# A change to a kernel

A Trainium2 kernel in raw Bass. Each change is traced through the code before it is run; then its result is given, and at the end why.

## The inputs

From the reference program:

~~~python
D_MODEL = 1024
BATCH = 1
SEQ = 512
DEPTH = 2
RG_WIDTH = 1024
RG_BLOCKS = 16
RG_BLOCK_DIM = RG_WIDTH // RG_BLOCKS
CONV_WIDTH = 4
RG_C = 8.0
SB_HEADS = 8
SB_HEAD_DIM = 64
SB_WIDTH = SB_HEADS * SB_HEAD_DIM
FOX_HEADS = 8
FOX_HEAD_DIM = 64
FOX_WIDTH = FOX_HEADS * FOX_HEAD_DIM
N_BRANCHES = 3
D_FF = 2816
Q_BLOCK = 128
N_SUBLAYERS = 3
EPS = 1e-6
IN_SIZES = (RG_WIDTH, RG_WIDTH, 3 * SB_WIDTH, 3 * FOX_WIDTH, FOX_HEADS, N_BRANCHES * D_MODEL)
N_IN = sum(IN_SIZES)
kernel_name = "hybrid_rglru_stickbreak_fox_macaron_adaln"
_drawn_inputs = setup_inputs
def setup_inputs(seed: int = 0) -> dict:
    key = jax.random.key(seed)
    ks = jax.random.split(key, 32)
    f32 = jnp.float32
    L, D = DEPTH, D_MODEL
    def nrm(k, shape, fan_in, mult=1.0):
        return jax.random.normal(k, shape, f32) * (mult * fan_in ** -0.5)
    def gain(k, shape):
        return 1.0 + 0.01 * jax.random.normal(k, shape, f32)
    def small(k, shape):
        return 0.01 * jax.random.normal(k, shape, f32)
    a_c = jax.random.uniform(ks[12], (L, RG_WIDTH), f32, 0.9, 0.999)
    a = a_c ** (1.0 / RG_C)
    rg_lam = jnp.log(a) - jnp.log1p(-a)
    return {
        "x": jax.random.normal(ks[0], (BATCH, SEQ, D), f32),
        "c": jax.random.normal(ks[1], (BATCH, D), f32),
        "ffn1_norm": gain(ks[2], (L, D)),
        "ffn1_w1": nrm(ks[3], (L, D, D_FF), D),
        "ffn1_w3": nrm(ks[4], (L, D, D_FF), D),
        "ffn1_w2": nrm(ks[5], (L, D_FF, D), D_FF),
        "mix_norm": gain(ks[6], (L, D)),
        "w_in": nrm(ks[7], (L, D, N_IN), D),
        "conv_w": nrm(ks[8], (L, CONV_WIDTH, RG_WIDTH), CONV_WIDTH),
        "conv_b": small(ks[9], (L, RG_WIDTH)),
        "rg_wa": nrm(ks[10], (L, RG_BLOCKS, RG_BLOCK_DIM, RG_BLOCK_DIM), RG_BLOCK_DIM),
        "rg_ba": small(ks[11], (L, RG_WIDTH)),
        "rg_wx": nrm(ks[13], (L, RG_BLOCKS, RG_BLOCK_DIM, RG_BLOCK_DIM), RG_BLOCK_DIM),
        "rg_bx": small(ks[14], (L, RG_WIDTH)),
        "rg_lam": rg_lam,
        "fox_bf": jax.random.uniform(ks[15], (L, FOX_HEADS), f32, 2.0, 5.0),
        "merge_b": small(ks[16], (L, N_BRANCHES * D)),
        "w_rg": nrm(ks[17], (L, RG_WIDTH, D), RG_WIDTH),
        "w_sb": nrm(ks[18], (L, SB_WIDTH, D), SB_WIDTH),
        "w_fox": nrm(ks[19], (L, FOX_WIDTH, D), FOX_WIDTH),
        "w_o": nrm(ks[20], (L, D, D), D),
        "ffn2_norm": gain(ks[21], (L, D)),
        "ffn2_w1": nrm(ks[22], (L, D, D_FF), D),
        "ffn2_w3": nrm(ks[23], (L, D, D_FF), D),
        "ffn2_w2": nrm(ks[24], (L, D_FF, D), D_FF),
        "ada_w": nrm(ks[25], (L, D, N_SUBLAYERS * 3 * D), D, 0.1),
        "ada_b": small(ks[26], (L, N_SUBLAYERS * 3 * D)),
        "final_norm": gain(ks[27], (D,)),
        "final_ada_w": nrm(ks[28], (D, 2 * D), D, 0.1),
        "final_ada_b": small(ks[29], (2 * D,)),
    }
def setup_inputs(seed=0):
    import zlib
    import numpy as np
    out = dict(_drawn_inputs(seed))
    spreads = {}
    factors = {'ffn1_norm': 8.0,
     'mix_norm': 7.141,
     'rg_ba': 40.046,
     'rg_bx': 32.16,
     'merge_b': 25.251,
     'ffn2_norm': 27.759,
     'final_norm': 39.027,
     'final_ada_b': 4.052,
     'conv_b': 5.665}
    for name, (base, spread) in spreads.items():
        noise = np.random.default_rng([zlib.crc32(name.encode()), seed]).standard_normal(out[name].shape)
        drawn = base * np.exp(spread * noise) if base else spread * noise
        out[name] = __import__('jax').numpy.asarray(drawn.astype(out[name].dtype))
    for name, factor in factors.items():
        out[name] = (out[name] * factor).astype(out[name].dtype)
    return out
~~~

## The kernel

This version passes the check below. Parts that the changes do not touch are left out, as marked.

~~~python
from contextlib import ExitStack
import concourse.bass as bass
from concourse import mybir
F32 = mybir.dt.float32
F32R = mybir.dt.float32r
ALU = mybir.AluOpType
ACT = mybir.ActivationFunctionType
AX = mybir.AxisListType
P = 128
D = 1024
T = 512
DEPTH = 2
DFF = 2816
KD = D // P
KF = DFF // P
UB = 8
# ... lines 17 to 21 left out
HALF = (slice(0, T // 2), slice(T // 2, T))
NEG = -(2.0 ** 100)
FFN_UNITS = 2 * KF + KF * KD // UB
U_FFN = (0, FFN_UNITS + 88)
# ... lines 26 to 30 left out
UNITS = 2 * FFN_UNITS + 88
AHEAD = 3
RAW, RING = 2, 4
# ... lines 34 to 64 left out
V_CONVW = 96
V_CONVB, V_BA, V_BX, V_LAM = 128, 136, 144, 152
V_MERGEB = 160
# ... lines 68 to 89 left out
    def __init__(self, sem, per_layer, before=0):
        self.sem, self.per_layer, self.before = sem, per_layer, before
    def at(self, l, k):
        count = l * self.per_layer + (k + self.before)
        assert count > 0
        return count
def trunk(nc, w_units, ada_w, vecs, wf_in, wab, c_rows, x_in, out):
    with ExitStack() as ctx:
        def sb(name, shape, dt=F32):
            return ctx.enter_context(nc.sbuf_tensor(name, shape, dt))
        def sig(name, per_layer=0, before=0):
            return Signal(ctx.enter_context(nc.semaphore(name)), per_layer, before)
        x = sb("x", [P, KD, T])
        h_hi = sb("h_hi", [P, KD, T], F32R)
        h_lo = sb("h_lo", [P, KD, T], F32R)
        raw = [sb(f"raw{i}", [P, UB, P]) for i in range(RAW)]
        w_base = nc.sbuf_base
        w_hi = [sb(f"w_hi{i}", [P, UB, P], F32R) for i in range(RING)]
        w_lo = [sb(f"w_lo{i}", [P, UB, P], F32R) for i in range(RING)]
# ... lines 109 to 117 left out
        mod = sb("mod", [P, 72])
        nscale = sb("nscale", [P, 3, KD])
        gatec = sb("gatec", [P, KD])
# ... lines 121 to 135 left out
        def at(name, offset, shape, dt=F32):
            size = 4
            for s in shape[1:]:
                size *= s
            assert offset + size <= ARENA, (name, offset + size)
            return nc.alloc_sbuf_tensor_at(name, shape, dt, offset=base + offset)
# ... lines 142 to 144 left out
        tmp = [at(f"tmp{i}", 98304 + 2048 * i, [P, T]) for i in range(4)]
# ... lines 146 to 159 left out
        part = at("part", 49152, [P, KD, T])
# ... lines 161 to 189 left out
        bank = [ctx.enter_context(nc.psum_tensor(f"bank{i}", [P, T], F32))[:, :] for i in range(4)]
        bank45 = ctx.enter_context(nc.psum_tensor("bank45", [P, 2 * T], F32))
# ... lines 192 to 200 left out
        raw_loaded = [sig(f"raw_loaded{i}", 16 * UNITS // RAW, -16) for i in range(RAW)]
# ... lines 202 to 210 left out
        unit_hi = sig("unit_hi", UNITS)
        unit_lo = sig("unit_lo", UNITS)
        unit_done = sig("unit_done", UNITS)
        ada_done = sig("ada_done", 72, 16)
        mod_set = sig("mod_set", 3)
        nscale_set = sig("nscale_set", 3)
        gate_set = sig("gate_set", 3)
        x_ready = sig("x_ready", 28)
        sq_ready = sig("sq_ready", 28)
        sqsum_ready = sig("sqsum_ready", 25)
        half_done = sig("half_done", 4)
        sumsq = sig("sumsq", 6)
# ... lines 223 to 229 stand in the diff
        g_ready = sig("g_ready", 2 * KF)
        gh_ready = sig("gh_ready", 2 * KF)
        gl_ready = sig("gl_ready", 2 * KF)
# ... lines 233 to 314 left out
        def _(sp):
            def load_unit(l, u):
# ... lines 317 to 319 left out
                sp.dma_start(raw[u % RAW][:, :, :], w_units[l * UNITS + u]).then_inc(raw_loaded[u % RAW].sem, 16)
# ... lines 321 to 369 left out
        def _(gp):
# ... lines 371 to 385 left out
            def lo(l, u):
                gp.wait_ge(unit_hi.sem, unit_hi.at(l, u + 1))
                s = u % RING
                nc.gpsimd.tensor_tensor(w_lo[s][:, :, :], raw[u % RAW][:, :, :], w_hi[s][:, :, :].bitcast(F32),
                                        ALU.subtract).then_inc(unit_lo.sem, 1)
            def wab_lo_part(l, c):
                gp.wait_ge(wabh.sem, wabh.at(l, c + 1))
                nc.gpsimd.tensor_tensor(wab_lo[c % 2][:, :, :], wab_raw[:, c, :, :],
                                        wab_hi[c % 2][:, :, :].bitcast(F32), ALU.subtract).then_inc(wabl.sem, 1)
            def first_lo(u):
# ... lines 396 to 398 left out
                nc.gpsimd.tensor_tensor(dst[:, :, :], src[:, :, :], hi[:, :, :].bitcast(F32),
                                        ALU.subtract).then_inc(unit_lo.sem, 1)
            def first_xr(k):
                if k >= 2:
                    gp.wait_ge(hf_0.sem, k - 1)
                nc.gpsimd.tensor_tensor(tmp[k % 2][:, :], x[:, k, :], rstd[:, :], ALU.mult).then_inc(xr_0.sem, 1)
# ... lines 405 to 424 left out
        def _(act):
            A = nc.scalar.activation
            def tick(l, u):
                n = u + AHEAD
                if l * UNITS + n >= DEPTH * UNITS:
                    return
                if l == 0 and n in EXTRA:
                    return
                slot = n % RAW
                act.wait_ge(raw_loaded[slot].sem, raw_loaded[slot].at(l, 16 * (n // RAW + 1)))
                act.wait_ge(unit_done.sem, unit_done.at(l, n - RING + 1))
                A(w_hi[n % RING][:, :, :], raw[slot][:, :, :], ACT.Copy).then_inc(unit_hi.sem, 1)
# ... lines 437 to 447 left out
            def first_h(k):
                shift, scale = mod[:, k:k + 1], nscale[:, 0, k:k + 1]
                act.wait_ge(ada_done.sem, G0 * k + 2)
                A(shift, shift, ACT.Identity, bias=vec[:, V_ADAB + k:V_ADAB + k + 1]).then_inc(mod_0.sem, 1)
                A(scale, mod[:, KD + k:KD + k + 1], ACT.Identity, bias=spc[:, 5, k:k + 1],
                  scale=vec[:, V_NORM1 + k:V_NORM1 + k + 1]).then_inc(mod_0.sem, 1)
# ... lines 454 to 457 left out
                A(h_hi[:, k, :], tmp[k % 2][:, :], ACT.Identity, bias=shift, scale=scale).then_inc(hh_0.sem, 1)
                if k >= 2:
                    act.wait_ge(hl_0.sem, k - 1)
                A(bank[6 + k % 2][:, :], tmp[k % 2][:, :], ACT.Identity, bias=shift, scale=scale).then_inc(hf_0.sem, 1)
            def square(l, m, n, h=None):
                cols = slice(0, T) if h is None else HALF[h]
                if m >= 0:
                    act.wait_ge(x_ready.sem, x_ready.at(l, X_AT(m, n, h)))
                if n >= 3:
                    act.wait_ge(sqsum_ready.sem, sqsum_ready.at(l, SQ_BASE[m] + n - 2))
                dst = sqsum if n == 0 else bank[RS] if n == KD - 1 and h == 0 else tmp[n % 2]
                A(dst[:, cols], x[:, n, cols], ACT.Square).then_inc(sq_ready.sem, 1)
            def norm(l, m, h):
                act.wait_ge(sumsq.sem, sumsq.at(l, 2 * m + h + 1))
                A(rstd[:, HALF[h]], bank[BS][:, HALF[h]], ACT.Ln, bias=eps_col[:, 0:1], scale=1.0 / D)\
                    .then_inc(ln_ready.sem, 1)
                act.wait_ge(ln_ready.sem, ln_ready.at(l, 2 * m + h + 1))
                A(bank[RS][:, HALF[h]], rstd[:, HALF[h]], ACT.Exp, scale=-0.5).then_inc(rstd_ready.sem, 1)
            def h_round(l, m, group, h, between={}):
                act.wait_ge(nscale_set.sem, nscale_set.at(l, m + 1))
# ... lines 478 to 490 stand in the diff
                u0 = U_FFN[s]
                for f in range(KF):
                    if f:
                        tick(l, u0 + 2 * f)
                    tick(l, u0 + 2 * f + 1)
# ... lines 496 to 500 left out
                    A(tmp[f % 2][:, :], bank[2 * (f % 2)][:, :], ACT.Silu).then_inc(silu_ready.sem, 1)
                tick(l, u0 + 2 * KF)
                g_round(l, s, KF - 1)
                u = 2 * KF + 1
                for n in range(KD - 1):
                    while u < 2 * KF + ((n + 1) * KF + UB - 1) // UB:
                        tick(l, u0 + u)
                        u += 1
                    square(l, 2 * s, n)
                nc.scalar.preload_act_table_set("natural_log_exp_and_others")
                square(l, 2 * s, KD - 1, 0)
                norm(l, 2 * s, 0)
                tick(l, u0 + FFN_UNITS - 2)
            def g_round(l, s, f):
                act.wait_ge(g_ready.sem, g_ready.at(l, s * KF + f + 1))
                A(g_hi[:, f, :], tmp[2 + f % 2][:, :], ACT.Copy).then_inc(gh_ready.sem, 1)
            def rg_1(l, c):
# ... lines 518 to 523 left out
                A(xa[c % 2][:, :], bank[2 * (c % 2)][:, :], ACT.Identity, bias=vec[:, V_CONVB + c:V_CONVB + c + 1],
                  scale=vec[:, V_CONVW + 24 + c:V_CONVW + 25 + c]).then_inc(xa0_ready.sem, 1)
# ... lines 526 to 535 left out
            def rg_2(l, c0, nxt):
# ... lines 537 to 539 left out
                for c in both:
                    s, b = c % 2, 4 + 2 * (c % 2)
                    act.wait_ge(unit_done.sem, unit_done.at(l, U_GATE0(c) + 1))
                    A(part[:, c, :], bank[2 * s + 1][:, :], ACT.Sigmoid,
                      bias=vec[:, V_MERGEB + c:V_MERGEB + c + 1]).then_inc(sg0_ready.sem, 1)
# ... lines 545 to 552 left out
                for c in both:
# ... lines 554 to 558 left out
                    A(gt[c % 2][:, :], gr[c % 2][:, :], ACT.Tanh, scale=pos_sp[:, c:c + 1]).then_inc(t_ready.sem, 1)
                nc.scalar.preload_act_table_set("natural_log_exp_and_others")
                for c in both:
                    act.wait_ge(t_ready.sem, t_ready.at(l, c + 1))
                    A(gr[c % 2][:, :], gr[c % 2][:, :], ACT.Exp, scale=neg_sp[:, c:c + 1]).then_inc(a_ready.sem, 1)
                if c0 == 0:
# ... lines 565 to 567 left out
                    A(fx_b[:, :], fx_b[:, :], ACT.Exp, scale=-1.0).then_inc(fx_act.sem, 1)
                    act.wait_ge(fx_act.sem, fx_act.at(l, 2))
                    A(fx_b[:, :], fx_b[:, :], ACT.Ln, bias=one_col[0:HEADS, 0:1]).then_inc(fx_act.sem, 1)
# ... lines 571 to 575 left out
            def q_round(l, p):
# ... lines 577 to 582 left out
                A(q_hi[:, :], bank[QKV_BANK(p, 0)][:, :], ACT.Copy, scale=HD ** -0.5).then_inc(qh.sem, 1)
# ... lines 584 to 607 left out
            def sb_1(l, p, e):
# ... lines 609 to 618 left out
                A(e_f[e][:, :], e_f[e][:, :], ACT.Exp, scale=-1.0).then_inc(exp_ready.sem, 1)
                act.wait_ge(exp_ready.sem, exp_ready.at(l, n + 1))
                for part in PART:
                    A(e_f[e][:, part], e_f[e][:, part], ACT.Ln, bias=one_col[:, 0:1]).then_inc(lnp_ready.sem, 1)
# ... lines 623 to 627 left out
            def fx_1(l, p, e):
                n = 2 * (p - 4) + e
                act.wait_ge(max_ready.sem, max_ready.at(l, TT * n + TT))
                for i in range(TT):
                    b, o = FX_AT[i]
                    A(e_f[e][:, 512 * b + o:512 * b + o + P * (i + 1)], bank[ZB[e][b]][:, o:o + P * (i + 1)], ACT.Exp,
                      bias=negmax[:, e, i:i + 1], accum_out=psums[:, e, i:i + 1]).then_inc(p_ready.sem, 1)
# ... lines 635 to 652 left out
            def gate(l, kind, n):
# ... lines 654 to 659 left out
                A((sg1 if kind == GATE1 else sg2)[n % 4][:, :], bank[GATE_BANK(kind, n)][:, :], ACT.Sigmoid,
                  bias=vec[:, col:col + 1]).then_inc(sg_ready.sem, 1)
# ... lines 662 to 664 left out
            def merge(l, n):
                tick(l, U_T(COMB, n))
                act.wait_ge(mx_step.sem, mx_step.at(l, 4 * n + 4))
                A(mx_hi[:, n, :], part[:, n, :], ACT.Copy).then_inc(mxh.sem, 1)
# ... lines 669 to 674 left out
            for n in range(KD):
# ... lines 676 to 679 left out
                A((tmp[n % 2] if n else sqsum)[:, :], x[:, n, :], ACT.Square).then_inc(sq_0.sem, 1)
# ... lines 681 to 684 left out
            A(rstd[:, :], bank[BS][:, :], ACT.Ln, bias=eps_col[:, 0:1], scale=1.0 / D).then_inc(ln_0.sem, 1)
            act.wait_ge(ln_0.sem, 1)
            A(rstd[:, :], rstd[:, :], ACT.Exp, scale=-0.5).then_inc(rstd_0.sem, 1)
# ... lines 688 to 693 left out
                             (nones_r[:, :], cst[0][:, 0:128]), (mask_sb[:, :], cst[1][:, 128:256]),
                             (mask_fx[:, :], cst[1][:, 256:384]), (pick[:, :], ident[:, 0:HEADS])):
                A(dst, src, ACT.Copy).then_inc(consts_v.sem, 1)
            act.wait_ge(consts_v.sem, 6)
# ... lines 698 to 711 stand in the diff
                act.wait_ge(wf_zero.sem, 1)
                A(wf_hi, wf_raw[:, :, :], ACT.Copy).then_inc(wfh.sem, 1)
                act.wait_ge(sp_step.sem, sp_step.at(l, 1))
                A(spc[:, 1, :], spc[:, 0, :], ACT.Exp).then_inc(sp_exp.sem, 1)
# ... lines 716 to 723 left out
                for p in range(4):
                    tick(l, U_WRG(2 * p))
# ... lines 726 to 761 left out
                for n in range(KD - 1):
                    tick(l, U_WO + n)
                    if n % 2 == 1:
                        square(l, 1, n - 1)
                        square(l, 1, n)
                nc.scalar.preload_act_table_set("natural_log_exp_and_others")
                square(l, 1, KD - 2, 0)
                square(l, 1, KD - 1, 0)
                norm(l, 1, 0)
                tick(l, U_WO + KD - 1)
# ... lines 772 to 778 stand in the diff
                ffn(l, 1)
            act.wait_ge(nscale_set.sem, nscale_set.at(DEPTH, 0))
            for h in range(2):
                if h:
                    norm(DEPTH, -1, 1)
                for k in range(KD):
                    act.wait_ge(xr_ready.sem, xr_ready.at(DEPTH, 8 * h + k + 1))
                    t = fin[k // 2][:, k % 2, HALF[h]]
                    A(t, t, ACT.Identity, bias=mod[:, k:k + 1], scale=nscale[:, 0, k:k + 1]).then_inc(fin_ready.sem, 1)
                if h == 0:
                    square(DEPTH - 1, 2, KD - 1, 1)
        @block.vector
        def _(dve):
            V = nc.vector
            def ada_tile(l, a):
                col = (a + 16) % 72
                dve.wait_ge(ada_loaded[a % 2].sem, ada_loaded[a % 2].at(l, 16 * (a // 2 + 1)))
                V.tensor_tensor_reduce(ada[a % 2][:, :], ada[a % 2][:, :], c_act[:, :], 1.0, 0.0, ALU.mult, ALU.add,
                                       mod[:, col:col + 1]).then_inc(ada_done.sem, 1)
            def mod_bias(l, a1, c0, c1):
                dve.wait_ge(ada_done.sem, ada_done.at(l, a1))
                V.tensor_tensor(mod[:, c0:c1], mod[:, c0:c1], vec[:, V_ADAB + c0:V_ADAB + c1],
                                ALU.add).then_inc(mod_set.sem, 1)
            def scale_col(l, k, vnorm, group):
                dve.wait_ge(mod_set.sem, mod_set.at(l, k))
                V.scalar_tensor_tensor(out=nscale[:, group, :], in0=mod[:, 24 * group + 8:24 * group + 16], scalar=1.0,
                                       in1=vec[:, vnorm:vnorm + 8], op0=ALU.add,
                                       op1=ALU.mult).then_inc(nscale_set.sem, 1)
            def gate_col(l, s, group, half):
                V.tensor_scalar(gatec[:, :], mod[:, 24 * group + 16:24 * group + 24], 1.0, half, ALU.add,
                                ALU.mult).then_inc(gate_set.sem, 1)
                dve.wait_ge(gate_set.sem, gate_set.at(l, s + 1))
            def square_add(l, m, n, h=None):
                if n == 0:
                    return
                cols = slice(0, T) if h is None else HALF[h]
                done = SQ_BASE[m] + X_AT(m, n, h) - X_BASE[m] - 1
                dve.wait_ge(sq_ready.sem, sq_ready.at(l, X_AT(m, n, h)))
                if n > 1:
                    dve.wait_ge(sqsum_ready.sem, sqsum_ready.at(l, done - 1))
# ... lines 819 to 843 stand in the diff
                tiles = (lambda u: [u] if u < 56 else []) if s == 0 else (
                    lambda u: [56 + u - 6] if 6 <= u < 22 else [])
                def gl(f):
                    dve.wait_ge(gh_ready.sem, gh_ready.at(l, s * KF + f + 1))
                    V.tensor_tensor(g_lo[:, f, :], tmp[2 + f % 2][:, :], g_hi[:, f, :].bitcast(F32),
                                    ALU.subtract).then_inc(gl_ready.sem, 1)
                for f in range(KF):
# ... lines 851 to 856 left out
                    V.tensor_tensor(tmp[2 + f % 2][:, :], tmp[f % 2][:, :], bank[2 * (f % 2) + 1][:, :],
                                    ALU.mult).then_inc(g_ready.sem, 1)
# ... lines 859 to 888 left out
            def last_half(l, s):
                dve.wait_ge(unit_done.sem, unit_done.at(l, U_FFN[s] + FFN_UNITS))
                x_add(bank[7], KD - 1, HALF[1])
            def rg_1(l, c):
                s = c % 2
                dve.wait_ge(xa0_ready.sem, xa0_ready.at(l, c + 1))
                for j in range(3):
                    if j:
                        dve.wait_ge(conv.sem, conv.at(l, 3 * c + j))
                    V.scalar_tensor_tensor(out=xa[s][:, 3 - j:T], in0=bank[2 * s][:, 0:T - 3 + j],
                                           scalar=vec[:, V_CONVW + 8 * j + c:V_CONVW + 8 * j + c + 1],
                                           in1=xa[s][:, 3 - j:T], op0=ALU.mult, op1=ALU.add).then_inc(conv.sem, 1)
# ... lines 901 to 905 left out
                V.tensor_tensor(xa_lo[s][:, :], xa[s][:, :], xa_hi[s][:, :].bitcast(F32),
                                ALU.subtract).then_inc(xal.sem, 1)
            def rg_2(l, c0):
# ... lines 909 to 913 left out
                for c in both:
                    s = c % 2
                    dve.wait_ge(a_ready.sem, a_ready.at(l, c + 1))
                    V.tensor_tensor(asq[s][:, :], gr[s][:, :], gr[s][:, :], ALU.mult).then_inc(asq_ready.sem, 1)
                    dve.wait_ge(asq_ready.sem, asq_ready.at(l, c + 1))
                    V.scalar_tensor_tensor(out=gt[s][:, :], in0=asq[s][:, :], scalar=1.0, in1=gt[s][:, :], op0=ALU.add,
                                           op1=ALU.mult).then_inc(s_ready.sem, 1)
                def recur(c):
# ... lines 922 to 924 left out
                    V.tensor_tensor(gi[s][:, :], gt[s][:, :], gi[s][:, :], ALU.mult).then_inc(u_ready.sem, 1)
# ... lines 926 to 930 left out
                    V.tensor_tensor(gel[g][:, :], gel[g][:, :], gt[s][:, :], ALU.mult).then_inc(ya_ready.sem, 1)
# ... lines 932 to 934 left out
                    V.tensor_tensor(ya_lo[:, c, :], gel[g][:, :], ya_hi[:, c, :].bitcast(F32),
                                    ALU.subtract).then_inc(yal.sem, 1)
# ... lines 937 to 944 left out
            def softplus_lambda(l):
# ... lines 946 to 966 left out
                V.scalar_tensor_tensor(out=spc[:, 0, :], in0=spc[:, 4, :], scalar=2.0, in1=spc[:, 5, :],
                                       op0=ALU.mult, op1=ALU.add).then_inc(sp_exp.sem, 1)
                dve.wait_ge(sp_exp.sem, sp_exp.at(l, 2))
                V.tensor_scalar(neg_sp[:, :], spc[:, 0, :], -8.0, None, ALU.mult).then_inc(sp_set.sem, 1)
                V.tensor_scalar(pos_sp[:, :], spc[:, 0, :], 8.0, None, ALU.mult).then_inc(sp_set.sem, 1)
# ... lines 972 to 978 left out
            def forget_2(l):
                dve.wait_ge(fx_act.sem, fx_act.at(l, 1))
                V.memset(decay[:, :].bitcast(F32), 0.0).then_inc(nch.sem, 1)
                V.tensor_scalar(fx_a[:, :], fx_a[:, :], -1.0, 0.0, ALU.mult, ALU.max).then_inc(fx_step.sem, 1)
# ... lines 983 to 990 left out
                V.tensor_tensor(decay[QUAD:QUAD + HEADS, :], fx_c[:, :], decay[0:HEADS, :].bitcast(F32),
                                ALU.subtract).then_inc(ncl.sem, 1)
            def q_rest(l, p):
                dve.wait_ge(qh.sem, qh.at(l, p + 1))
                V.scalar_tensor_tensor(out=q_lo[:, :], in0=bank[QKV_BANK(p, 0)][:, :], scalar=HD ** -0.5,
                                       in1=q_hi[:, :].bitcast(F32), op0=ALU.mult,
                                       op1=ALU.subtract).then_inc(ql.sem, 1)
            def k_rest(l, p):
                dve.wait_ge(kh.sem, kh.at(l, p + 1))
                V.tensor_tensor(k_lo[:, :], bank[QKV_BANK(p, 1)][:, :], k_hi[:, :].bitcast(F32),
                                ALU.subtract).then_inc(kl.sem, 1)
# ... lines 1002 to 1011 left out
            def sb_softplus(l, p, e):
                n = 2 * p + e
                for h, part in enumerate(PART):
                    dve.wait_ge(lnp_ready.sem, lnp_ready.at(l, 2 * n + h + 1))
                    for c in ((1, 2), (0,))[h]:
                        o, w = CHUNK[c]
                        V.scalar_tensor_tensor(out=e_f[e][:, o:o + w], in0=bank[ZB[e][c]][:, 0:w], scalar=0.0,
                                               in1=e_f[e][:, o:o + w], op0=ALU.max,
                                               op1=ALU.add).then_inc(softplus.sem, 1)
                    done = 7 * n + (2, 5)[h]
                    dve.wait_ge(softplus.sem, softplus.at(l, done))
                    V.tensor_copy(e_hi[e][:, part], e_f[e][:, part]).then_inc(softplus.sem, 1)
                    dve.wait_ge(softplus.sem, softplus.at(l, done + 1))
                    V.tensor_tensor(e_lo[e][:, part], e_f[e][:, part], e_hi[e][:, part].bitcast(F32),
                                    ALU.subtract).then_inc(softplus.sem, 1)
            def sb_split(l, p, e):
# ... lines 1028 to 1031 left out
                V.tensor_tensor(e_lo[e][:, :], e_f[e][:, :], e_hi[e][:, :].bitcast(F32),
                                ALU.subtract).then_inc(el.sem, 1)
# ... lines 1034 to 1041 left out
            def fx_norm(l, p, e):
# ... lines 1043 to 1046 left out
                for i in range(TT):
                    b, o = FX_AT[i]
                    t = e_f[e][:, 512 * b + o:512 * b + o + P * (i + 1)]
                    V.tensor_scalar(t, t, rsums[:, e, i:i + 1], None, ALU.mult).then_inc(pn_ready.sem, 1)
            def fx_split(l, p, e):
                n = 2 * (p - 4) + e
                dve.wait_ge(ph.sem, ph.at(l, 3 * n + 3))
                for c, (o, w) in enumerate(CHUNK):
                    V.tensor_tensor(e_lo[e][:, o:o + w], bank[ZB[e][c]][:, 0:w], e_hi[e][:, o:o + w].bitcast(F32),
                                    ALU.subtract).then_inc(pl.sem, 1)
            def y_rest(l, p):
                dve.wait_ge(ybh.sem, ybh.at(l, p + 1))
                hi, lo = (ys_hi, ys_lo) if p < 4 else (yf_hi, yf_lo)
                V.tensor_tensor(lo[:, p % 4, :], bank[7][:, :], hi[:, p % 4, :].bitcast(F32),
                                ALU.subtract).then_inc(ybl.sem, 1)
            def first_part(l, n):
# ... lines 1063 to 1065 left out
                V.tensor_tensor(part[:, n, :], part[:, n, :], bank[7][:, :], ALU.mult).then_inc(part_ready.sem, 1)
            def merge(l, n):
# ... lines 1068 to 1072 left out
                for g in range(2):
                    V.tensor_tensor(sg[g][:, :], sg[g][:, :], bank[4 + 2 * (n % 2) + g][:, :],
                                    ALU.mult).then_inc(mx_step.sem, 1)
                for g in range(2):
                    dve.wait_ge(mx_step.sem, mx_step.at(l, 4 * n + (1, 3)[g]))
                    V.tensor_tensor(part[:, n, :], part[:, n, :], sg[g][:, :], ALU.add).then_inc(mx_step.sem, 1)
                dve.wait_ge(mxh.sem, mxh.at(l, n + 1))
                V.tensor_tensor(mx_lo[:, n, :], part[:, n, :], mx_hi[:, n, :].bitcast(F32),
                                ALU.subtract).then_inc(mxl.sem, 1)
# ... lines 1082 to 1084 left out
            def first_ada(k):
                dve.wait_ge(ada0_loaded[k].sem, 16)
                for i in range(G0):
                    V.tensor_tensor_reduce(ada0[k][:, i, :], ada0[k][:, i, :], bank45[:, :], 1.0, 0.0, ALU.mult,
                                           ALU.add, mod[:, KD * i + k:KD * i + k + 1]).then_inc(ada_done.sem, 1)
            def first_rest(k):
                dve.wait_ge(hf_0.sem, k + 1)
                V.tensor_tensor(h_lo[:, k, :], bank[6 + k % 2][:, :], h_hi[:, k, :].bitcast(F32),
                                ALU.subtract).then_inc(hl_0.sem, 1)
            for n in range(1, KD):
# ... lines 1095 to 1097 left out
                V.tensor_tensor(sqsum[:, :], sqsum[:, :], tmp[n % 2][:, :], ALU.add).then_inc(sqsum_0.sem, 1)
            dve.wait_ge(vec_loaded.sem, 16)
            V.scalar_tensor_tensor(out=spc[:, 5, :], in0=vec[:, V_ADAB + KD:V_ADAB + 2 * KD], scalar=1.0,
                                   in1=vec[:, V_NORM1:V_NORM1 + KD], op0=ALU.add, op1=ALU.mult).then_inc(gb_0.sem, 1)
            dve.wait_ge(silu_c.sem, 1)
            dve.wait_ge(c_wide.sem, 1)
            first_ada(0)
            for k in range(1, KD):
                first_ada(k)
                first_rest(k - 1)
# ... lines 1108 to 1118 stand in the diff
                                ALU.subtract).then_inc(wfl.sem, 1)
                softplus_lambda(l)
                rg_1(l, 0)
                rg_1(l, 1)
# ... lines 1123 to 1155 left out
                for n in range(KD - 2):
                    dve.wait_ge(unit_done.sem, unit_done.at(l, U_WO + n + 1))
                    x_add(bank[n % 4], n)
                    square_add(l, 1, n)
                for n in (KD - 2, KD - 1):
                    dve.wait_ge(half_done.sem, half_done.at(l, n - KD + 4))
                    x_add(bank[WO_LAST[0][n - KD + 2]], n, HALF[0])
                    square_add(l, 1, n, 0)
# ... lines 1164 to 1175 stand in the diff
                for k in range(KD):
                    V.tensor_tensor(fin[k // 2][:, k % 2, HALF[h]], x[:, k, HALF[h]], bank[RS][:, HALF[h]],
                                    ALU.mult).then_inc(xr_ready.sem, 1)
                if h == 0:
                    last_half(DEPTH - 1, 1)
                    square_add(DEPTH - 1, 2, KD - 1, 1)
        @block.tensor
        def _(pe):
            def mm3(o, wh, wl, xh, xl, start, stop):
                nc.tensor.matmul(o, wh, xh, start=start, stop=False, skip_group_check=True)
                nc.tensor.matmul(o, wh, xl, start=False, stop=False, skip_group_check=True)
                return nc.tensor.matmul(o, wl, xh, start=False, stop=stop, skip_group_check=True)
            def unit(l, u, bnk, hi, lo):
                s = u % RING
                pe.wait_ge(unit_lo.sem, unit_lo.at(l, u + 1))
                for k in range(KD):
                    i = mm3(bnk, w_hi[s][:, k, :], w_lo[s][:, k, :], hi[:, k, :], lo[:, k, :], k == 0, k == KD - 1)
                i.then_inc(unit_done.sem, 1)
            def pair(l, u, b0, b1, hi, lo, ready=None):
# ... lines 1195 to 1197 left out
                else:
                    tiles = [(w_hi[(u + j) % RING], w_lo[(u + j) % RING]) for j in range(2)]
                for k in range(KD):
                    if ready:
                        pe.wait_ge(ready.sem, ready.at(l, k + 1))
                    for (wh, wl), b in zip(tiles, (b0, b1)):
                        i = mm3(bank[b][:, :], wh[:, k, :], wl[:, k, :], hi[:, k, :], lo[:, k, :], k == 0,
                                k == KD - 1)
# ... lines 1206 to 1235 stand in the diff
                for k in range(KD):
                    part(1, k, (0, 1))
                    if k >= 4:
                        part(1, k - 4, (2, 3))
                for k in range(KD - 4, KD):
                    part(1, k, (2, 3))
            def sum_squares(l, m, h):
# ... lines 1243 to 1245 left out
                nc.tensor.matmul(bank[BS][:, HALF[h]], ones_r[:, :].bitcast(F32), sqsum[:, HALF[h]], start=h == 0,
                                 stop=True, skip_group_check=True).then_inc(sumsq.sem, 1)
            def first_h(k, js):
                if js[0] == 0:
                    pe.wait_ge(hh_0.sem, k + 1)
                for j in js:
                    for w in (w_hi, w_lo):
                        if k == 0:
                            pe.wait_ge((unit_hi if w is w_hi else unit_lo).sem, j + 1)
                        nc.tensor.matmul(bank[j][:, :], w[j][:, k, :], h_hi[:, k, :], start=k == 0 and w is w_hi,
# ... lines 1256 to 1263 left out
            def ffn(l, s):
# ... lines 1265 to 1284 left out
                for b in range((KD - 1) * KF):
# ... lines 1286 to 1293 left out
                    sl = (2 * KF + u0 + u) % RING
# ... lines 1295 to 1301 left out
                for h in range(2):
                    for k in range(KF):
# ... lines 1304 to 1308 left out
                        sl = (2 * KF + u0 + u) % RING
# ... lines 1310 to 1326 left out
            def scores(l, p):
# ... lines 1328 to 1356 left out
                def add(dst, left, right):
# ... lines 1358 to 1457 left out
            for l in range(DEPTH):
# ... lines 1459 to 1518 left out
                for kind, n in TAIL[2:]:
# ... lines 1520 to 1534 left out
                    for j in range(KD):
                        hi, lo = (ys_hi, ys_lo) if j < 4 else (yf_hi, yf_lo)
                        i = mm3(bank[4 + 2 * (n % 2) + j // 4][:, :], w_hi[s][:, j, :], w_lo[s][:, j, :],
# ... lines 1538 to 1544 left out
                    unit(l, U_WO + n, bank[n % 4][:, :], mx_hi, mx_lo)
                pe.wait_ge(x_ready.sem, x_ready.at(l, X_AT(1, 3)))
                pe.wait_ge(unit_lo.sem, unit_lo.at(l, U_WO + KD))
                for h in range(2):
# ... lines 1549 to 1555 stand in the diff
                            sum_squares(l, 1, 0)
                ffn(l, 1)
            sum_squares(DEPTH, -1, 1)
ZB = [(4, 5, 6), (1, 2, 3)]
def QKV_BANK(p, j):
    return j if p == 0 else 0
def GATE_BANK(kind, n):
# ... lines 1563 to 1570 stand in the diff
    def cols(w):
        k, n = w.shape
        return w.reshape(k // P, P, n // P, P).transpose(2, 1, 0, 3)
    units = np.zeros((DEPTH * UNITS, P, UB, P), np.float32)
    for l in range(DEPTH):
        o = l * UNITS
        def ffn(u, w1, w3, w2):
            units[u:u + 2 * KF:2] = cols(w1)
            units[u + 1:u + 2 * KF:2] = cols(w3)
            d = cols(w2).transpose(0, 2, 1, 3).reshape(-1, UB, P, P)
            units[u + 2 * KF:u + FFN_UNITS] = d.transpose(0, 2, 1, 3)
        ffn(o + U_FFN[0], g["ffn1_w1"][l], g["ffn1_w3"][l], g["ffn1_w2"][l])
        ffn(o + U_FFN[1], g["ffn2_w1"][l], g["ffn2_w3"][l], g["ffn2_w2"][l])
        win = g["w_in"][l]
        a = cols(win[:, 0:2 * D])
        mg = cols(win[:, 2 * D + 3072 + HEADS:])
        rg = cols(g["w_rg"][l])
# ... lines 1588 to 1647 left out
~~~

## The check

Each version is built for the chip and then run in the instruction-level simulator with its race detector on. The run must end, and the outputs must be finite and agree with the reference within bounds. A version can fail by a data race, a semaphore race, a deadlock, NaN or inf, wrong values, a read of memory that it has not written, or a refusal by the build. The simulator fills memory that was never written with NaN and refuses most reads of bytes that still belong to an earlier tile. The race detector takes semaphore waits and drains, with what follows from them, as order. Queue order serves between TensorE's matmuls and transposes, except in the row-tile case below; on another engine it does not order a compute instruction's write after an earlier compute instruction's read, whatever the distance. It also counts as data races, when nothing orders them, two engines on one PSUM bank and 32-partition quadrant, reads included; two matmuls from different row tiles of one tiling mode into one bank and quadrant; and two Pool instructions in which different Q7 cores both read or both write the same 16 partitions, the cores being counted from each operand's start partition. A wait on an engine's compute instruction covers its earlier compute instructions. Most reads of SBUF or PSUM bytes last written under another tensor's name are refused, padding included.

## Change 1, to the kernel above

~~~diff
--- before.py
+++ after.py
@@ -223,7 +223,6 @@
         ln_ready = sig("ln_ready", 6)
         rstd_ready = sig("rstd_ready", 6)
         xr_ready = sig("xr_ready", 48, -16)
-        hf_ready = sig("hf_ready", 48, -16)
         hh_ready = sig("hh_ready", 48, -16)
         hl_ready = sig("hl_ready", 48, -16)
         silu_ready = sig("silu_ready", 2 * KF)
@@ -478,13 +477,8 @@
                 for k in range(KD):
                     j = 16 * (m + 1) + 8 * h + k
                     act.wait_ge(xr_ready.sem, xr_ready.at(l, j + 1))
-                    shift, scale = mod[:, 24 * group + k:24 * group + k + 1], nscale[:, group, k:k + 1]
-                    A(h_hi[:, k, HALF[h]], tmp[k % 2][:, HALF[h]], ACT.Identity, bias=shift,
-                      scale=scale).then_inc(hh_ready.sem, 1)
-                    if k or h:
-                        act.wait_ge(hl_ready.sem, hl_ready.at(l, j))
-                    A(bank[HF][:, HALF[h]], tmp[k % 2][:, HALF[h]], ACT.Identity, bias=shift,
-                      scale=scale).then_inc(hf_ready.sem, 1)
+                    shift = mod[:, 24 * group + k:24 * group + k + 1]
+                    A(h_hi[:, k, HALF[h]], bank[HF[h][k % 2]][:, HALF[h]], ACT.Identity, bias=shift).then_inc(hh_ready.sem, 1)
                     if k in between:
                         between[k]()
             def ffn(l, s):
@@ -698,14 +692,14 @@
             A(pick[QUAD:2 * QUAD, :], ident[QUAD:2 * QUAD, QUAD:QUAD + HEADS], ACT.Copy).then_inc(consts_v.sem, 1)
             for l in range(DEPTH):
                 if l:
-                    h_round(l, -1, 0, 0, {0: lambda: tick(l - 1, UNITS - 1), 3: lambda: square(l - 1, 2, KD - 1, 1),
-                                          4: lambda: tick(l, 0)})
+                    h_round(l, -1, 0, 0, {0: lambda: tick(l - 1, UNITS - 1), 3: lambda: tick(l, 0),
+                                          4: lambda: square(l - 1, 2, KD - 1, 1)})
                     norm(l, -1, 1)
                     h_round(l, -1, 0, 1)
                 nc.scalar.preload_act_table_set("silu_and_others")
                 ffn(l, 0)
-                h_round(l, 0, 1, 0, {0: lambda: tick(l, FFN_UNITS - 1), 3: lambda: square(l, 0, KD - 1, 1),
-                                     4: lambda: tick(l, FFN_UNITS)})
+                h_round(l, 0, 1, 0, {0: lambda: tick(l, FFN_UNITS - 1), 3: lambda: tick(l, FFN_UNITS),
+                                     4: lambda: square(l, 0, KD - 1, 1)})
                 norm(l, 0, 1)
                 h_round(l, 0, 1, 1)
                 act.wait_ge(wf_loaded.sem, wf_loaded.at(l, 16))
@@ -772,7 +766,7 @@
                 def second_squares():
                     square(l, 1, KD - 2, 1)
                     square(l, 1, KD - 1, 1)
-                h_round(l, 1, 2, 0, {2: second_squares, 4: lambda: tick(l, U_FFN[1])})
+                h_round(l, 1, 2, 0, {3: second_squares, 4: lambda: tick(l, U_FFN[1])})
                 norm(l, 1, 1)
                 h_round(l, 1, 2, 1)
                 nc.scalar.preload_act_table_set("silu_and_others")
@@ -819,25 +813,29 @@
                 src = bank[RS] if n == KD - 1 and h == 0 else tmp[n % 2]
                 V.tensor_tensor(sqsum[:, cols], sqsum[:, cols], src[:, cols],
                                 ALU.add).then_inc(sqsum_ready.sem, 1)
-            def h_tiles(l, m, h, between={}):
+            def h_tiles(l, m, group, h, between={}):
                 dve.wait_ge(rstd_ready.sem, rstd_ready.at(l, 2 * m + h + 1))
+                dve.wait_ge(nscale_set.sem, nscale_set.at(l, m + 1))
                 j0 = 16 * (m + 1) + 8 * h
                 def rest(k):
-                    dve.wait_ge(hf_ready.sem, hf_ready.at(l, j0 + k + 1))
-                    V.tensor_tensor(h_lo[:, k, HALF[h]], bank[HF][:, HALF[h]],
-                                    h_hi[:, k, HALF[h]].bitcast(F32), ALU.subtract).then_inc(hl_ready.sem, 1)
+                    shift = mod[:, 24 * group + k:24 * group + k + 1]
+                    dve.wait_ge(hh_ready.sem, hh_ready.at(l, j0 + k + 1))
+                    V.scalar_tensor_tensor(out=h_lo[:, k, HALF[h]], in0=bank[HF[h][k % 2]][:, HALF[h]], scalar=shift,
+                                           in1=h_hi[:, k, HALF[h]].bitcast(F32), op0=ALU.add,
+                                           op1=ALU.subtract).then_inc(hl_ready.sem, 1)
                 for k in range(KD):
                     if k >= 2:
-                        dve.wait_ge(hf_ready.sem, hf_ready.at(l, j0 + k - 1))
-                    V.tensor_tensor(tmp[k % 2][:, HALF[h]], x[:, k, HALF[h]], bank[RS][:, HALF[h]],
-                                    ALU.mult).then_inc(xr_ready.sem, 1)
+                        dve.wait_ge(hl_ready.sem, hl_ready.at(l, j0 + k - 1))
+                    V.scalar_tensor_tensor(out=bank[HF[h][k % 2]][:, HALF[h]], in0=x[:, k, HALF[h]],
+                                           scalar=nscale[:, group, k:k + 1], in1=bank[RS][:, HALF[h]], op0=ALU.mult,
+                                           op1=ALU.mult).then_inc(xr_ready.sem, 1)
                     if k:
                         rest(k - 1)
                     if k in between:
                         between[k]()
                 rest(KD - 1)
-            def x_add(bnk, n, cols=slice(0, T)):
-                V.scalar_tensor_tensor(out=x[:, n, cols], in0=bnk[:, cols], scalar=gatec[:, n:n + 1], in1=x[:, n, cols],
+            def x_add(bnk, n, cols=slice(0, T), at=None):
+                V.scalar_tensor_tensor(out=x[:, n, cols], in0=bnk[:, at or cols], scalar=gatec[:, n:n + 1], in1=x[:, n, cols],
                                        op0=ALU.mult, op1=ALU.add).then_inc(x_ready.sem, 1)
             def ffn(l, s):
                 u0 = U_FFN[s]
@@ -1108,11 +1106,11 @@
             first_rest(KD - 1)
             for l in range(DEPTH):
                 if l:
-                    h_tiles(l, -1, 0, {3: lambda: last_half(l - 1, 1), 5: lambda: square_add(l - 1, 2, KD - 1, 1)})
-                    h_tiles(l, -1, 1)
+                    h_tiles(l, -1, 0, 0, {3: lambda: last_half(l - 1, 1), 5: lambda: square_add(l - 1, 2, KD - 1, 1)})
+                    h_tiles(l, -1, 0, 1)
                 ffn(l, 0)
-                h_tiles(l, 0, 0, {3: lambda: last_half(l, 0), 5: lambda: square_add(l, 0, KD - 1, 1)})
-                h_tiles(l, 0, 1)
+                h_tiles(l, 0, 1, 0, {3: lambda: last_half(l, 0), 5: lambda: square_add(l, 0, KD - 1, 1)})
+                h_tiles(l, 0, 1, 1)
                 gate_col(l, 1, 1, 1.0)
                 dve.wait_ge(wfh.sem, wfh.at(l, 1))
                 V.tensor_tensor(wf_lo, wf_raw[:, :, :], wf_hi.bitcast(F32),
@@ -1164,12 +1162,12 @@
                 def second_adds():
                     dve.wait_ge(unit_done.sem, unit_done.at(l, U_WO + KD))
                     for n in (KD - 2, KD - 1):
-                        x_add(bank[WO_LAST[1][n - KD + 2]], n, HALF[1])
+                        x_add(bank[WO_LAST[1][n - KD + 2]], n, HALF[1], HALF[n - KD + 2])
                 def second_sums():
                     for n in (KD - 2, KD - 1):
                         square_add(l, 1, n, 1)
-                h_tiles(l, 1, 0, {2: second_adds, 4: second_sums})
-                h_tiles(l, 1, 1)
+                h_tiles(l, 1, 2, 0, {2: second_adds, 4: second_sums})
+                h_tiles(l, 1, 2, 1)
                 ffn(l, 1)
             for h in range(2):
                 dve.wait_ge(rstd_ready.sem, rstd_ready.at(DEPTH, -2 + h + 1))
@@ -1206,30 +1204,37 @@
                         if k == KD - 1:
                             i.then_inc(unit_done.sem, 1)
             def after_norm(l, u, m):
-                def part(h, k, js):
-                    e = 16 * (m + 1) + 8 * h + k + 1
+                def high(h, k, js):
                     if js[0] == 0:
-                        pe.wait_ge(hh_ready.sem, hh_ready.at(l, e))
+                        pe.wait_ge(hh_ready.sem, hh_ready.at(l, 16 * (m + 1) + 8 * h + k + 1))
                     if h == 0 and k == 0:
                         pe.wait_ge(unit_lo.sem, unit_lo.at(l, u + js[-1] + 1))
                     for j in js:
                         for w in (w_hi, w_lo):
                             nc.tensor.matmul(bank[j][:, HALF[h]], w[(u + j) % RING][:, k, :], h_hi[:, k, HALF[h]],
                                              start=h == 0 and k == 0 and w is w_hi, stop=False, skip_group_check=True)
+                def low(h, k, js):
                     if js[0] == 0:
-                        pe.wait_ge(hl_ready.sem, hl_ready.at(l, e))
+                        pe.wait_ge(hl_ready.sem, hl_ready.at(l, 16 * (m + 1) + 8 * h + k + 1))
                     for j in js:
                         i = nc.tensor.matmul(bank[j][:, HALF[h]], w_hi[(u + j) % RING][:, k, :], h_lo[:, k, HALF[h]],
                                              start=False, stop=k == KD - 1, skip_group_check=True)
                         if h == 1 and k == KD - 1:
                             i.then_inc(unit_done.sem, 1)
+                def part(h, k, js):
+                    high(h, k, js)
+                    low(h, k, js)
+                lag = 2 if m == 1 else 1
                 for k in range(KD):
                     if k == KD - 1:
                         sum_squares(l, m, 1)
-                    part(0, k, (0, 1))
-                    if k >= 3:
-                        part(0, k - 3, (2,))
-                for k in range(KD - 3, KD):
+                    high(0, k, (0, 1))
+                    if k:
+                        low(0, k - 1, (0, 1))
+                    if k >= lag:
+                        part(0, k - lag, (2,))
+                low(0, KD - 1, (0, 1))
+                for k in range(KD - lag, KD):
                     part(0, k, (2,))
                 for k in range(KD):
                     part(0, k, (3,))
@@ -1549,7 +1554,7 @@
                     for n in (KD - 2, KD - 1):
                         sl = (U_WO + n) % RING
                         for k in range(KD):
-                            i = mm3(bank[WO_LAST[h][n - KD + 2]][:, HALF[h]], w_hi[sl][:, k, :], w_lo[sl][:, k, :],
+                            i = mm3(bank[WO_LAST[h][n - KD + 2]][:, HALF[h and n - KD + 2]], w_hi[sl][:, k, :], w_lo[sl][:, k, :],
                                     mx_hi[:, k, HALF[h]], mx_lo[:, k, HALF[h]], k == 0, k == KD - 1)
                         i.then_inc((half_done, unit_done)[h].sem, 1)
                         if h == 1 and n == KD - 2:
@@ -1563,8 +1568,9 @@
     if n < 2 or kind == GATE1 and n < FILL:
         return 7 if kind == GATE1 else 0
     return 2 * (n % 2) + kind - 1
-RS, HF = 4, 5
-WO_LAST = ((4, 5), (3, 7))
+RS = 4
+HF = ((5, 3), (5, 7))
+WO_LAST = ((4, 5), (7, 7))
 def _layout(inputs):
     import numpy as np
     g = {k: np.asarray(v, dtype=v.dtype) for k, v in inputs.items()}
~~~

### Trace

1. Hunks in order.
- `hf_ready` is deleted.
- ACT `h_round`: one pass from `bank[HF[h][k % 2]]` with bias only; the second pass and its `hl_ready` wait go.
- ACT `between` keys: the tick moves 4→3 and the square 3→4; for m=1 `second_squares` moves 2→3.
- DVE `h_tiles`: gains `group` and an `nscale_set` wait. The product goes to PSUM, and `rest` becomes an add/subtract STT that waits on `hh_ready`.
- `x_add`: gains `at`. `second_adds` reads bank 7 by `HALF[n - KD + 2]`.
- PE `after_norm`: split into `high` and `low`, with lag 1 or 2.
- PE WO tail: output half `HALF[h and n-KD+2]`.
- Constants: `HF=((5,3),(5,7))`, `WO_LAST=((4,5),(7,7))`.

2. Operand legality. The product STT has in0 `x` (SBUF), in1 `bank[RS]` (PSUM), a [P,1] SBUF scalar and an fp32 PSUM output. `rest` has in0 PSUM and in1 `h_hi` in SBUF. The Trainium skill's PSUM page allows one PSUM tensor input per VectorE instruction and requires 4-byte writes; both instructions keep to that. All operands start at partition 0. `at or cols` works because a slice is truthy, and `.sem` increments inside `x_add` do not use the name `at`.

3. Arithmetic. Old: h = tmp·nscale + shift, with tmp = x·rstd. New: PSUM = (x·nscale)·rstd, h_hi = round(PSUM+shift), h_lo = (PSUM+shift)−h_hi. Only the order of rounding changes, and fp32 holds it.

4. Two-slot rotation, h=0, with j0 the base.
- k=0: DVE writes bank 5, xr j0+1.
- k=1: writes bank 3, xr j0+2; `rest(0)` waits hh j0+1, reads bank 5, hl j0+1.
- k=2: waits hl j0+1, which is `rest(0)`, then writes bank 5. ACT's read of tile 0 ended before `rest(0)`. `rest(1)` waits hh j0+2.
- k=5: waits hl j0+4 (`rest(3)`), writes bank 3.
- k=7: waits hl j0+6 (`rest(5)`), writes bank 3; then `rest(6)` and the final `rest(7)`.

Could ACT and DVE share a bank? ACT reads tile k between xr k and hh k. Meanwhile DVE is on the other slot's bank, on RS=4 or, in the h=0 `between` calls `last_half` and `second_adds`, on bank 7, which is no slot of h=0, and `rest(k)` waits for hh k. No overlap.

5. From h=0 to h=1. DVE first waits `rstd_ready` for h=1. ACT issues `norm` after reading all eight tiles, so every DVE read of bank 4 in h=0 has completed through xr. While ACT's Exp writes bank 4, DVE can only be in `rest(7)` on bank 3. Tile 0 of h=1 writes bank 5's HALF[1]; `rest(6)` read HALF[0], so the bytes differ.

6. Does PE touch bank 3 while h=0 tiles sit there? Inside the k loop PE writes banks 0, 1, 2, and `sum_squares` writes `bank[BS]`. BS's value is left out, but bank 3 is tested further: `part(0, k, (3,))` comes after `low(0, KD - 1, (0, 1))`, which waits hl for k=7. That covers ACT's and DVE's last reads of bank 3. The first matmul there has start=True, so leftover DVE data is overwritten; HALF[1] is overwritten later because its bits were cleared with the bank. In h=1 the tiles use 5 and 7, PE 0–3.

7. Earlier users of bank 3. For m=1, `x_add(bank[3], 3)` reads it. DVE's write to bank 3 comes after `rstd_ready`, which follows x_ready→sq_ready→sqsum→sumsq, so the old read is ordered by semaphores. In the FFN case the down-projection bank choices are left out, but any x_add before the h=0 norm is on the same chain, and the only later read printed is `last_half` on bank 7.

8. Bank 7 for m=1. At h=1, n=6 writes HALF[0] (`1 and 0` = 0) and n=7 writes HALF[1]. Does n=7's start spoil n=6? It clears bits, not data, and n=6's 24 matmuls have ended. `second_adds` waits `U_WO + KD` and reads HALF[0] for n=6 and HALF[1] for n=7, into x's HALF[1]. With h=0, `HALF[0]` goes to banks 4 and 5 as before. Earlier bank 7 reads belong to merge 7, before its mxl. Tiles of h=1 write bank 7 HALF[1] after the x_add read: that read's x_ready leads ACT's square, then sqsum, sumsq and rstd for h=1.

9. Cross waits, m=0. DVE's `between[3]` waits only for the last FFN unit, issued on PE before `after_norm`. ACT's `between[4]` square needs that x_add. DVE k=4 gives xr 5, `rest(3)` needs hh 4; k=5's `rest(4)` needs hh 5, given before the square; then `square_add` needs the square. No cycle. ACT's tick at key 3 loads n=FFN_UNITS+3 and waits unit_done FFN_UNITS, already due. For l=1, m=−1, `tick(l,0)` waits unit_done UNITS, likewise due.

10. m=1. DVE's adds at key 2 come first, ACT squares after hh of k=3, DVE's sums at key 4 after `rest(3)`. DVE reaches them with xr 5 given. PE's `sum_squares(l,m,1)` at k=7 needs these sums, and DVE needs nothing from PE in return. Closed.

11. PE lag. Lag 1: at k=1 `low(0,0,(0,1))` waits hl 1, then `part(0,0,(2,))` uses the same tile and waits unit_lo u+3. That unit comes from ACT's key 0 tick; for m=1 from the tick before `h_round`. The bank 2 tail, k=7 for lag 1 or 6,7 for lag 2, follows `low(0,7)`. Each h_lo read is covered. unit_done still increments only at h=1, k=7, in j order 0,1 then 2,3.

12. Removed waits and `tmp`. Squares write tmp[n%2] HALF[1]; old readers are square_add n−2, covered by the `sqsum_ready` wait. In the FFN, Silu overwrites tmp[0] and tmp[1]: ACT has passed `norm(…,1)`, whose sumsq needs the last sums. The intermediate reads of tmp by `h_round` no longer exist.

13. New DVE reads of `mod` and `nscale`. DVE waits the same `nscale_set` count as ACT: 1, 2, 3 for m=0, m=1, next m=−1. That covers earlier DVE instructions writing shift. Overwrites: after m=−1, `ffn(l,0)` writes mod columns 16–71, shift was 0–7; after m=1, `ffn(l,1)` writes 0–15, shift was 48–55. Later reuse passes PE waits on hl and DVE waits on unit_done.

14. x reuse: `last_half` and `second_adds` write HALF[1] while h=0 tiles read HALF[0]. Semaphore totals stay at 16 per norm for xr, hh and hl.

15. Weighing. No printed line opens a race or cycle. The riskiest access is DVE's use of bank 3 during h=0, beside PE; it is closed by `low(0, KD - 1, (0, 1))` waiting on `hl_ready` before bank 3's first matmul, and by moving WO's n=6 tail to bank 7. What remains is the unseen FFN tail and the value of BS. The forecast is a pass.

Verdict before the run: it passes the check (chance of passing: 85 in 100).

### Result

The version passed the check. It also gave the right result on a Trainium2 chip.

## Why change 1 passed

A near version failed with a data race:

~~~text
PsumBankConflict: PSUM bank conflict (core 0): Activation READ(bank45) and the earlier DVE WRITE(bank45) both use PSUM bank 5, partitions 0-31, and nothing orders them: the earlier instruction is DVE instruction #229 and engine Activation is only synchronized with DVE instructions through #228.
[cut]
~~~

From that version to this one:

~~~diff
--- before.py
+++ after.py
@@ -479,5 +479,5 @@
                     act.wait_ge(xr_ready.sem, xr_ready.at(l, j + 1))
                     shift = mod[:, 24 * group + k:24 * group + k + 1]
-                    A(h_hi[:, k, HALF[h]], bank[HF][:, HALF[k % 2]], ACT.Identity, bias=shift).then_inc(hh_ready.sem, 1)
+                    A(h_hi[:, k, HALF[h]], bank[HF[h][k % 2]][:, HALF[h]], ACT.Identity, bias=shift).then_inc(hh_ready.sem, 1)
                     if k in between:
                         between[k]()
@@ -821,11 +821,11 @@
                     shift = mod[:, 24 * group + k:24 * group + k + 1]
                     dve.wait_ge(hh_ready.sem, hh_ready.at(l, j0 + k + 1))
-                    V.scalar_tensor_tensor(out=h_lo[:, k, HALF[h]], in0=bank[HF][:, HALF[k % 2]], scalar=shift,
+                    V.scalar_tensor_tensor(out=h_lo[:, k, HALF[h]], in0=bank[HF[h][k % 2]][:, HALF[h]], scalar=shift,
                                            in1=h_hi[:, k, HALF[h]].bitcast(F32), op0=ALU.add,
                                            op1=ALU.subtract).then_inc(hl_ready.sem, 1)
                 for k in range(KD):
                     if k >= 2:
-                        dve.wait_ge(hh_ready.sem, hh_ready.at(l, j0 + k - 1))
-                    V.scalar_tensor_tensor(out=bank[HF][:, HALF[k % 2]], in0=x[:, k, HALF[h]],
+                        dve.wait_ge(hl_ready.sem, hl_ready.at(l, j0 + k - 1))
+                    V.scalar_tensor_tensor(out=bank[HF[h][k % 2]][:, HALF[h]], in0=x[:, k, HALF[h]],
                                            scalar=nscale[:, group, k:k + 1], in1=bank[RS][:, HALF[h]], op0=ALU.mult,
                                            op1=ALU.mult).then_inc(xr_ready.sem, 1)
@@ -835,6 +835,6 @@
                         between[k]()
                 rest(KD - 1)
-            def x_add(bnk, n, cols=slice(0, T)):
-                V.scalar_tensor_tensor(out=x[:, n, cols], in0=bnk[:, cols], scalar=gatec[:, n:n + 1], in1=x[:, n, cols],
+            def x_add(bnk, n, cols=slice(0, T), at=None):
+                V.scalar_tensor_tensor(out=x[:, n, cols], in0=bnk[:, at or cols], scalar=gatec[:, n:n + 1], in1=x[:, n, cols],
                                        op0=ALU.mult, op1=ALU.add).then_inc(x_ready.sem, 1)
             def ffn(l, s):
@@ -1163,5 +1163,5 @@
                     dve.wait_ge(unit_done.sem, unit_done.at(l, U_WO + KD))
                     for n in (KD - 2, KD - 1):
-                        x_add(bank[WO_LAST[1][n - KD + 2]], n, HALF[1])
+                        x_add(bank[WO_LAST[1][n - KD + 2]], n, HALF[1], HALF[n - KD + 2])
                 def second_sums():
                     for n in (KD - 2, KD - 1):
@@ -1555,5 +1555,5 @@
                         sl = (U_WO + n) % RING
                         for k in range(KD):
-                            i = mm3(bank[WO_LAST[h][n - KD + 2]][:, HALF[h]], w_hi[sl][:, k, :], w_lo[sl][:, k, :],
+                            i = mm3(bank[WO_LAST[h][n - KD + 2]][:, HALF[h and n - KD + 2]], w_hi[sl][:, k, :], w_lo[sl][:, k, :],
                                     mx_hi[:, k, HALF[h]], mx_lo[:, k, HALF[h]], k == 0, k == KD - 1)
                         i.then_inc((half_done, unit_done)[h].sem, 1)
@@ -1569,6 +1569,7 @@
         return 7 if kind == GATE1 else 0
     return 2 * (n % 2) + kind - 1
-RS, HF = 4, 5
-WO_LAST = ((4, 5), (3, 7))
+RS = 4
+HF = ((5, 3), (5, 7))
+WO_LAST = ((4, 5), (7, 7))
 def _layout(inputs):
     import numpy as np
~~~

The product tile now passes through PSUM. `V.scalar_tensor_tensor(out=bank[HF[h][k % 2]]...)` may write tile k+1 while ACT still reads tile k, because at k=1 DVE waits for nothing from ACT, and at k≥2 it waits only for `hl_ready` of tile k-2.

With `HF = ((5, 3), (5, 7))` those tiles lie in different banks. The same slot returns two tiles later, behind `dve.wait_ge(hl_ready.sem, hl_ready.at(l, j0 + k - 1))`. That wait covers DVE's own read, and through `hh_ready` it covers ACT's read too.

The near version separated tiles only by `HALF[k % 2]` inside bank 5. ACT waited for its own tile's `xr_ready`. The message has ACT ordered through DVE #228, while the bank 5 write is #229: likely product 0 and product 1. Disjoint columns do not help. The deciding rule is that two engines' accesses to one bank and 32-partition quadrant must be ordered, stated by the message, the check and the Trainium skill's PSUM page.

Slot bank 3 is free because `WO_LAST = ((4, 5), (7, 7))` moves the n=6 second half to bank 7. There `HALF[h and n - KD + 2]` keeps n=6 and n=7 apart, and `second_adds` waits for both. PE reaches bank 3 only after `low(0, KD - 1, (0, 1))` has waited for tile 7's `hl_ready`.

The trace in hindsight. The forecast was right. Step 4 decided it: it asked whether ACT and DVE could share a bank and closed this with the alternating slots and the `hl_ready` wait. That is the conflict in the near version's message. Steps 6 and 8 closed the two companion risks, PE on bank 3 and the two WO halves in bank 7. One sentence in step 5 is false, without effect on the verdict: while ACT's Exp writes bank 4, DVE need not be in `rest(7)` on bank 3. It may still be in `rest(6)` on bank 5, since ACT's last tile waits only for product 7's `xr_ready`, which DVE gives before `rest(6)`, and no printed wait before that Exp covers `rest(6)`. Neither bank is bank 4, so the step's conclusion stands. Steps 6, 7, 9 and 10 leaned partly on left-out lines: the value of `BS`, the FFN tail's banks and order, and the waits inside `sum_squares`. The pass settles these for the check, and the chip run gave the right result. Step 15 ranked PE beside bank 3 as the riskiest access, while the near run failed on ACT beside DVE in bank 5.

To carry over. When a staging tile moves from SBUF to PSUM and is double-buffered between two engines, check that the two slots are in different banks, since disjoint columns of one bank still collide. Then check that each borrowed bank's other users are ordered before and after.
